# A change to a kernel

A Trainium2 kernel in Tile. Each change is traced through the code before it is run; then its result is given, and at the end why.

## The inputs

From the reference program:

~~~python
D_MODEL = 1024
BATCH = 1
SEQ = 512
DEPTH = 1
CHUNK = 64
N_MIXERS = 3
N_LAYERS_A = len(range(0, DEPTH, N_MIXERS))
N_LAYERS_B = len(range(1, DEPTH, N_MIXERS))
N_LAYERS_C = len(range(2, DEPTH, N_MIXERS))
RMS_EPS = 1e-6
D_FF = 4 * D_MODEL
CONV_W = 4
GDN_DK = 128
GDN_DV = 128
GDN_HEADS = D_MODEL // GDN_DK
GDN_QK = GDN_HEADS * GDN_DK
GDN_V = GDN_HEADS * GDN_DV
GDN_CONV_CH = 2 * GDN_QK + GDN_V
GDN_IN = GDN_CONV_CH + GDN_V + 2 * GDN_HEADS
S5_GROUP = 16
S5_GROUPS = D_MODEL // S5_GROUP
S5_STATE = 64
M2_INNER = 2 * D_MODEL
M2_HEAD_DIM = 64
M2_HEADS = M2_INNER // M2_HEAD_DIM
M2_GROUPS = 8
M2_HPG = M2_HEADS // M2_GROUPS
M2_STATE = 128
M2_BC = M2_GROUPS * M2_STATE
M2_CONV_CH = M2_INNER + 2 * M2_BC
M2_IN = M2_INNER + M2_CONV_CH + M2_HEADS
HEAD_DIM = 64
CONV_HEADS = 4
ATTN_HEADS = 8
SGU_HEADS = 4
CONV_W_2 = CONV_HEADS * HEAD_DIM
ATTN_W = ATTN_HEADS * HEAD_DIM
SGU_W = SGU_HEADS * HEAD_DIM
D_MIX = CONV_W_2 + ATTN_W + SGU_W
CONV_WIDTH = 3
def setup_inputs(seed=0):
    out = dict(first_inputs(seed))
    for name, value in second_inputs(seed + 1).items():
        if name != "x":
            out[name + "_2"] = value
    return out
def setup_inputs(seed=0):
    import zlib
    import numpy as np
    out = dict(_drawn_inputs(seed))
    spreads = {}
    factors = {'norm_mlp_g': 2.73,
     'gdn_o_norm_g': 3.709,
     'q_norm_g_2': 5.472,
     'k_norm_g_2': 7.43,
     'sgu_norm_g_2': 6.456,
     'sgu_b_2': 4.743,
     'norm3_g_2': 35.703}
    for name, (base, spread) in spreads.items():
        noise = np.random.default_rng([zlib.crc32(name.encode()), seed]).standard_normal(out[name].shape)
        drawn = base * np.exp(spread * noise) if base else spread * noise
        out[name] = __import__('jax').numpy.asarray(drawn.astype(out[name].dtype))
    for name, factor in factors.items():
        out[name] = (out[name] * factor).astype(out[name].dtype)
    return out
~~~

## The kernel

This version passes the check below. Parts that the changes do not touch are left out, as marked.

~~~python
from contextlib import ExitStack
import concourse.bass as bass
import concourse.tile as tile
from concourse import mybir
from concourse._compat import with_exitstack
F32 = mybir.dt.float32
R = mybir.dt.float32r
BF16 = mybir.dt.bfloat16
AF = mybir.ActivationFunctionType
ALU = mybir.AluOpType
MUL, ADD, SUB, MAX, MIN = ALU.mult, ALU.add, ALU.subtract, ALU.max, ALU.min
P = 128
T = 512
KD = 8
NH = 8
NC = 4
STEP = 655
MM = 213
TR = 107
US = 6
UM = 5
UK = 3
WR = 2
PACE = 2800
OD = 4500
RD = 2000
HD = 4500
GD = 5500
R0 = 2500
R1 = 7500
RO = 4000
PL = 5
SQ = 2500
OQ = 8000
LAG = 2
MD = 1800
MS = 4000
_SP = [
# ... lines 39 to 45 left out
NSP = _n
class Mix:
    def __init__(self):
        self.now = 0
        self.sides = []
        self.filler = None
    def add(self, gen, delay=0):
        self.sides.append([self.now + delay, len(self.sides), gen])
    def _step(self, s):
        try:
            cost, delay = next(s[2])
        except StopIteration:
            self.sides.remove(s)
            return
        self.now += cost
        s[0] = self.now + delay
    def tick(self, cost):
        self.now += cost
        while self.sides:
            s = min(self.sides, key=lambda s: s[0])
            if s[0] > self.now:
                return
            self._step(s)
    def wait(self):
        s = min(self.sides, key=lambda s: s[0])
        if s[0] > self.now + 200 and self.filler is not None:
            cost = next(self.filler, None)
            if cost is not None:
                self.now += cost
                return
            self.filler = None
        self.now = max(self.now, s[0])
        self._step(s)
    def drain(self):
        while self.sides:
            self.wait()
class Big:
    def __init__(self, pool, name, dt):
        self.pool, self.name, self.dt, self.t = pool, name, dt, [None, None]
    def half(self, i):
        if self.t[i] is None:
            self.t[i] = self.pool.tile([P, 4, T], self.dt, tag="b", name=self.name)
        return self.t[i]
    def __getitem__(self, k):
        return self.half(k // 4)[:, k % 4]
    def chunks(self, k):
        return self[k].rearrange("p (c i) -> p c i", c=NC)
    def group(self, hg, c):
        return self.half(hg)[:, :, c * P:(c + 1) * P]
@with_exitstack
def tile_gdn_then_mix(ctx: ExitStack, tc: tile.TileContext, A: dict, out: bass.AP):
# ... lines 97 to 99 left out
    cst = ctx.enter_context(tc.tile_pool(name="cst", bufs=1))
    wp = ctx.enter_context(tc.tile_pool(name="wp", bufs=2))
    bp = ctx.enter_context(tc.tile_pool(name="bp", bufs=17))
    kp = ctx.enter_context(tc.tile_pool(name="kp", bufs=3))
    up = ctx.enter_context(tc.tile_pool(name="up", bufs=4))
    sp = ctx.enter_context(tc.tile_pool(name="sp", bufs=2))
    psm = ctx.enter_context(tc.tile_pool(name="psm", bufs=2, space=bass.MemoryType.PSUM))
    psg = ctx.enter_context(tc.tile_pool(name="psg", bufs=6, space=bass.MemoryType.PSUM))
    dr = ctx.enter_context(tc.tile_pool(name="dr", bufs=1, space=bass.MemoryType.DRAM))
    mix = Mix()
    def big(name, dt=F32):
        return Big(bp, name, dt)
    def k4(name, dt=F32, shape=(P, 2 * T)):
        return kp.tile(list(shape), dt, tag="k4", name=name)
    def um(name, shape=(P, T)):
        return up.tile(list(shape), F32, tag="um", name=name, bufs=UM)
    def us(name, shape=(P, T)):
        return up.tile(list(shape), F32, tag="us", name=name, bufs=US)
    def uk(name, shape=(P, T)):
        return up.tile(list(shape), F32, tag="uk", name=name, bufs=UK)
    def st(name, shape):
        return sp.tile(list(shape), F32, tag=name, name=name)
    def pmm(shape=(P, T), name="mm"):
        return psm.tile(list(shape), F32, tag="mm", name=name)
    def pg(shape=(P, 4, P), name="pg"):
        return psg.tile(list(shape), F32, tag="g", name=name)
    def f(ap):
        return ap.bitcast(F32)
    def split(src, H, L, scale=1.0, eng=v, pin=False):
        i = s.activation(out=H, in_=src, func=AF.Copy, scale=scale)
        if pin:
            tc.keep_in_program_order(i)
        if isinstance(scale, float):
            eng.tensor_tensor(out=L, in0=src, in1=f(H), op=SUB)
        else:
            v.scalar_tensor_tensor(out=L, in0=src, scalar=scale, in1=f(H), op0=MUL, op1=SUB)
    stores = []
    def wunit(ap, eng=v):
        n = ap.shape[1]
        raw = wp.tile([P, 1024], F32, tag="wr", name="wr", bufs=WR)
        nc.sync.dma_start(out=raw[:, :n], in_=ap)
        while stores:
            nc.sync.dma_start(**stores.pop(0))
        H = wp.tile([P, 1024], R, tag="wh", name="wh")
        L = wp.tile([P, 1024], R, tag="wl", name="wl")
        s.copy(H[:, :n], raw[:, :n])
        eng.tensor_tensor(out=L[:, :n], in0=raw[:, :n], in1=f(H[:, :n]), op=SUB)
        return H, L
    def mm3(ps, wH, wL, xH, xL, first, last):
        pe.matmul(ps, lhsT=wH, rhs=xH, start=first, stop=False)
        pe.matmul(ps, lhsT=wH, rhs=xL, start=False, stop=False)
        pe.matmul(ps, lhsT=wL, rhs=xH, start=False, stop=last)
    def proj(w_ap, xH, xL, order=range(KD), eng=v, ps=None):
        H, L = w_ap if isinstance(w_ap, tuple) else wunit(w_ap, eng)
        ps = pmm() if ps is None else ps
        for i, k in enumerate(order):
            o = slice(k * P, (k + 1) * P)
            mm3(ps, H[:, o], L[:, o], xH[k], xL[k], i == 0, i == KD - 1)
            if i < KD - 1:
                mix.tick(STEP)
        mix.now += STEP
        return ps
    def rsqrt(alloc, m, shape, pin=False):
        y0 = alloc("rs_y", shape)
        ln = s.activation(out=y0, in_=m, func=AF.Ln)
        if pin:
            tc.keep_in_program_order(ln)
        s.activation(out=y0, in_=y0, func=AF.Exp, scale=-0.5)
        t = alloc("rs_t", shape)
        v.tensor_tensor(out=t, in0=y0, in1=y0, op=MUL)
        v.scalar_tensor_tensor(out=t, in0=t, scalar=-0.5, in1=m, op0=MUL, op1=MUL)
        v.scalar_tensor_tensor(out=t, in0=t, scalar=1.5, in1=y0, op0=ADD, op1=MUL)
        return t
    def table(name):
        tc.keep_in_program_order(nc.scalar.preload_act_table_set(name))
    def sq_acc(acc, src, first, scale=1.0, eng=g, pin=False):
        t = acc if first else um("sq")
        i = s.activation(out=t, in_=src, func=AF.Square, scale=scale)
        if pin:
            tc.keep_in_program_order(i)
        if not first:
            eng.tensor_tensor(out=acc, in0=acc, in1=t, op=ADD)
    def row_sums(acc):
        ps = pg((P, NC), "prow")
        for c in range(NC):
            pe.matmul(ps[:, c:c + 1], lhsT=acc[:, c * P:(c + 1) * P], rhs=ones[:, 0:1], start=True, stop=True)
        return ps
    def mean_eps(acc):
        m = st("mn", (P, NC))
        v.tensor_scalar(out=m, in0=row_sums(acc), scalar1=1.0 / 1024, scalar2=1e-6, op0=MUL, op1=ADD)
        return m
    def spread(col):
        ps = pg((P, T), "pspread")
        for c in range(NC):
            pe.matmul(ps[:, c * P:(c + 1) * P], lhsT=col[:, c:c + 1].to_broadcast([P, P]), rhs=ident, start=True, stop=True)
        return ps
    def row_form(ps, lhs, rhs):
        for c in range(NC):
            pe.matmul(ps[32 * c:32 * c + 32], lhsT=lhs(c), rhs=rhs(c), start=True, stop=True)
        return ps
    def mean_rows(acc):
        m = us("m", (P, P))
        ps = row_form(pg((P, P), "prow"), lambda c: ones, lambda c: acc[:, c * P:(c + 1) * P])
        v.tensor_scalar(out=m, in0=ps, scalar1=1.0 / 1024, scalar2=1e-6, op0=MUL, op1=ADD)
        return m
    def over_rows(dst, t, name):
        d = dr.tile([NC, P], F32, name=name)
        nc.sync.dma_start(out=d, in_=t[0:P:32])
        over(dst.rearrange("p (c i) -> p c i", c=NC), d)
    def store(ps, n, name):
        t = sp.tile([n, P], F32, tag="row", name="row", bufs=1)
        s.copy(t, ps)
        d = dr.tile([n, P], F32, name=name)
        nc.sync.dma_start(out=d, in_=t)
        return d
    def over(dst, d):
        n = dst.shape[0]
        nc.sync.dma_start(out=dst, in_=d.unsqueeze(0).to_broadcast([n] + list(d.shape)))
    ones = cst.tile([P, 32], F32, name="ones")
    ident = cst.tile([P, P], F32, name="ident")
    tri = cst.tile([P, P], F32, name="tri")
    prm = cst.tile([P, NSP], F32, name="prm")
    v.memset(ones, 1.0)
    table("natural_log_exp_and_others")
    def par(name, j=0, n=1):
        o, _ = _OFF[name]
        return prm[:, o + j:o + j + n]
    def raw_half(raw, ap, i):
        nc.sync.dma_start(out=raw[:, 512 * i:512 * i + 512], in_=ap[:, 512 * i:512 * i + 512])
    x = big("x")
    cs = A["cst"]
    w0 = [[wp.tile([P, 1024], dt, tag=tag, name=tag, bufs=n) for dt, tag, n in ((F32, "wr", WR), (R, "wh", 2), (R, "wl", 2))] for _ in range(2)]
    wab = us("wab", (P, KD, 32))
    def load_x(k):
        nc.sync.dma_start(out=x[k], in_=A["xT"][:, k])
    def load_w(w, i):
        o = slice(512 * i, 512 * i + 512)
        nc.sync.dma_start(out=w0[w][0][:, o], in_=A["wqkv"][(8, 0)[w]][:, o])
# ... lines 238 to 248 left out
    for k in (5, 6, 7):
        load_x(k)
    nc.sync.dma_start(out=ident, in_=cs[0])
    nc.sync.dma_start(out=tri, in_=cs[1])
    xH, xL = big("xH", R), big("xL", R)
    pab, pk0, pq0, pss = pg((P, T), "pab0"), pg((P, T), "mm"), pg((P, T), "mm"), pg((P, T), "pss0")
    sq = [(um if k < 4 else us)("sq") for k in range(KD)]
    def first(k, w):
        o = slice(k * P, (k + 1) * P)
        mm3((pk0, pq0)[w], w0[w][1][:, o], w0[w][2][:, o], xH[k], xL[k], k == 0, k == KD - 1)
    def first_ab(half):
        for j in range(4):
            k = 4 * half + j
            pe.matmul(pab[32 * j:32 * j + 32], lhsT=wab[:, k], rhs=x[k], start=half == 0, stop=half == 1)
    def first_sq(half):
        for j in range(4):
            pe.matmul(pss[32 * j:32 * j + 32], lhsT=ones, rhs=sq[4 * half + j], start=half == 0, stop=half == 1)
    def square(k):
        if k in (1, 3, 5):
            i = v.tensor_tensor(out=sq[k], in0=x[k], in1=x[k], op=MUL)
        else:
            i = s.activation(out=sq[k], in_=x[k], func=AF.Square)
        tc.keep_in_program_order(i)
    def split_w(w, i):
        o = slice(512 * i, 512 * i + 512)
        r_, H, L = w0[w]
        split(r_[:, o], H[:, o], L[:, o], pin=True)
    for k in range(KD):
        if k in (0, 4):
            split_w(0, k // 4)
        split(x[k], xH[k], xL[k], par("g1", k), pin=True)
        if k in (0, 4):
            split_w(1, k // 4)
# ... lines 282 to 292 left out
    ab, ssr = uk("ab"), uk("ssr")
    s.copy(ssr, pss)
    s.copy(ab, pab)
    sel = cst.tile([P, 32], F32, name="sel")
    v.tensor_reduce(out=sel, in_=ident.rearrange("p (j m) -> p m j", j=4), op=ADD, axis=mybir.AxisListType.X)
    first(4, 1)
    pm = pg((P, NC), "prow")
    for c in range(NC):
        pe.matmul(pm[:, c:c + 1], lhsT=ssr[:, c * P:(c + 1) * P], rhs=sel[:, 0:1], start=True, stop=True)
    m1 = st("mn", (P, NC))
    v.tensor_scalar(out=m1, in0=pm, scalar1=1.0 / 1024, scalar2=1e-6, op0=MUL, op1=ADD)
    r1 = cst.tile([P, NC], F32, name="r1")
    r1B = uk("r1B")
    v.tensor_copy(r1, rsqrt(st, m1, (P, NC)))
    pa = row_form(pg((P, P), "pab"), lambda c: sel, lambda c: ab[:, c * P:(c + 1) * P])
    abr = us("abr", (P, P))
    s.copy(abr, pa)
    first(5, 1)
    first(6, 1)
    s.copy(r1B, spread(r1))
    first(7, 1)
    cw = cst.tile([P, 24, 4], F32, name="cw")
    g.tensor_scalar(out=cw.rearrange("p a b -> p (a b)"), in0=par("conv", 0, 96), scalar1=0.5, scalar2=None, op0=MUL)
    goh = cst.tile([P, 1], F32, name="goh")
    g.tensor_scalar(out=goh, in0=par("go"), scalar1=0.5, scalar2=None, op0=MUL)
    gt = cst.tile([P, NC, NH], F32, name="gt")
    beta = cst.tile([P, NC, NH], F32, name="beta")
    ngt = cst.tile([P, NC, NH], F32, name="ngt")
    ea = cst.tile([P, NH], F32, name="ea")
    s.activation(out=ea, in_=par("alog", 0, NH), func=AF.Exp)
    gate_rows = []
    def gates():
        pt = pg((P, NC, 32), "pab")
        pe.transpose(pt.rearrange("p c m -> p (c m)"), abr, ident)
        a0, a1 = st("a0", (P, NC, NH)), st("a1", (P, NC, NH))
        ptr = us("ptr", (P, NC, 16))
        v.tensor_tensor(out=ptr, in0=pt[:, :, 0:16], in1=r1.unsqueeze(2).to_broadcast([P, NC, 16]), op=MUL)
        v.tensor_tensor(out=a0, in0=ptr[:, :, 0:NH], in1=par("dtb", 0, NH).unsqueeze(1).to_broadcast([P, NC, NH]), op=ADD)
        s.activation(out=beta, in_=ptr[:, :, NH:2 * NH], func=AF.Exp, scale=-1.0)
        s.activation(out=a1, in_=a0, func=AF.Abs)
        s.activation(out=a1, in_=a1, func=AF.Exp, scale=-1.0)
        s.activation(out=a1, in_=a1, func=AF.Ln, bias=1.0)
        v.scalar_tensor_tensor(out=a0, in0=a0, scalar=0.0, in1=a1, op0=MAX, op1=ADD)
        v.tensor_scalar(out=a0, in0=a0, scalar1=-1.0, scalar2=None, op0=MUL)
        v.tensor_tensor(out=gt, in0=a0, in1=ea.unsqueeze(1).to_broadcast([P, NC, NH]), op=MUL)
        v.tensor_scalar(out=beta, in0=beta, scalar1=1.0, scalar2=None, op0=ADD)
        v.reciprocal(out=beta, in_=beta)
        yield 100, GD
        pn = pg((P, NC, NH), "pn")
        pc = pg((NC * NH, P), "pc")
        pe.matmul(pc, lhsT=gt.rearrange("p c h -> p (c h)"), rhs=tri, start=True, stop=True)
        gate_rows.append(store(pc, NC * NH, "cum_d").rearrange("(c h) i -> h c i", h=NH))
        pe.matmul(pn, lhsT=tri, rhs=gt.rearrange("p c h -> p (c h)"), start=True, stop=True)
        v.tensor_scalar(out=ngt, in0=pn, scalar1=-1.0, scalar2=None, op0=MUL)
    kg, qg, kd, QK, N = big("kg"), big("qg"), big("kd"), big("QK"), big("N")
    Nd = bp.tile([P, 32, 32], F32, tag="b", name="Nd")
    ssk = cst.tile([P, NH, NC], F32, name="ssk")
    ssq = cst.tile([P, NH, NC], F32, name="ssq")
    sj = cst.tile([P, NH, NC], F32, name="sj")
    cd = cst.tile([P, NH, NC], F32, name="cd")
    def conv_silu(ps, m, dst=None):
        t = um("t")
        v.tensor_tensor(out=t, in0=ps, in1=r1B, op=MUL)
        u = um("u")
        s.activation(out=u, in_=t, func=AF.Copy, scale=cw[:, m, 3:4])
        for d in (1, 2, 3):
            v.scalar_tensor_tensor(out=u[:, d:], in0=t[:, :T - d], scalar=cw[:, m, 3 - d:4 - d], in1=u[:, d:], op0=MUL, op1=ADD)
        th = t
        s.activation(out=th, in_=u, func=AF.Tanh)
        u4 = u.rearrange("p (c i) -> p c i", c=NC)
        v.scalar_tensor_tensor(out=u4 if dst is None else dst, in0=th.rearrange("p (c i) -> p c i", c=NC), scalar=1.0,
                               in1=u4, op0=ADD, op1=MUL)
        return u4
    def head(h, kq):
        eg = us("eg", (P, NC, P))
        over(eg, gate_rows[0][h])
        yield 0, HD
        E = us("E", (P, NC, P))
        g.affine_select(out=E, in_=eg, pattern=[[0, NC], [1, P]], compare_op=ALU.is_ge, fill=-1e30, base=0, channel_multiplier=-1)
        s.activation(out=eg, in_=eg, func=AF.Exp)
        for c in range(NC):
            s.activation(out=E[:, c], in_=E[:, c], func=AF.Exp, bias=ngt[:, c, h:h + 1])
        g.tensor_copy(cd[:, h], eg[:, :, P - 1])
        yield 0, 200
        pk = pg(name="pk")
        for c in range(NC):
            pe.transpose(pk[:, c], kq[:, c, 0], ident)
        for c in range(NC):
            s.activation(out=st("jk", (P, P)), in_=pk[:, c], func=AF.Square, accum_out=ssk[:, h, c:c + 1])
        for c in range(NC):
            s.activation(out=kd.chunks(h)[:, c], in_=pk[:, c], func=AF.Copy, scale=E[:, c, P - 1:P])
        rk = st("rk", (P, NC))
        v.tensor_scalar(out=rk, in0=ssk[:, h], scalar1=1e-6, scalar2=None, op0=ADD)
        v.reciprocal(out=rk, in_=rk)
        v.tensor_tensor(out=sj[:, h], in0=rk, in1=beta[:, :, h], op=MUL)
        v.tensor_tensor(out=kg.chunks(h), in0=kq[:, :, 0], in1=eg, op=MUL)
        yield 4 * TR, 300
        pq = pg(name="pq")
        for c in range(NC):
            pe.transpose(pq[:, c], kq[:, c, 1], ident)
        for c in range(NC):
            s.activation(out=st("jk", (P, P)), in_=pq[:, c], func=AF.Square, accum_out=ssq[:, h, c:c + 1])
        v.tensor_tensor(out=qg.chunks(h), in0=kq[:, :, 1], in1=eg, op=MUL)
        yield 4 * TR, 300
        for half in range(2):
            pM = pg((P, 2, 2, P), "pM")
            for cc in range(2):
                c = 2 * half + cc
                pe.matmul(pM[:, cc], lhsT=kq[:, c, 0], rhs=kq[:, c], start=True, stop=True)
            for cc in range(2):
                c = 2 * half + cc
                v.scalar_tensor_tensor(out=N.chunks(h)[:, c], in0=pM[:, cc, 0], scalar=sj[:, h, c:c + 1], in1=E[:, c], op0=MUL, op1=MUL)
            v.tensor_tensor(out=QK.chunks(h)[:, 2 * half:2 * half + 2], in0=pM[:, :, 1], in1=E[:, 2 * half:2 * half + 2], op=MUL)
            if not half:
                yield 4 * MM, 300
        if h % 4 == 3:
            Nh = N.half(h // 4).rearrange("p h (c i) -> p (h c) i", c=NC)
            for b in range(4):
                q = slice(32 * b, 32 * b + 32)
                (s.copy if h == 7 else g.tensor_copy)(Nd[q, 4 * h - 12:4 * h + 4], Nh[q, :, q])
        yield 4 * MM, 0
    kq = k4("kq", shape=(P, NC, 2, P))
    mix.add(gates(), 0)
    mix.tick(0)
    conv_silu(pk0, 8, kq[:, :, 0])
    conv_silu(pq0, 0, kq[:, :, 1])
    mix.add(head(0, kq), 6500)
    for h in range(1, NH):
        kq = k4("kq", shape=(P, NC, 2, P))
        conv_silu(proj(A["wqkv"][8 + h], xH, xL), 8 + h, kq[:, :, 0])
        mix.tick(0)
        conv_silu(proj(A["wqkv"][h], xH, xL), h, kq[:, :, 1])
        mix.tick(0)
        mix.add(head(h, kq), 0)
        mix.tick(0)
    G_d = dr.tile([NH, P, T], F32, name="G_d")
    def gate(h):
        ps = proj(A["wgate"][h], xH, xL)
        z = um("z")
        v.tensor_tensor(out=z, in0=ps, in1=r1B, op=MUL)
        G = um("G")
        s.activation(out=G, in_=z, func=AF.Tanh, scale=0.5)
        v.scalar_tensor_tensor(out=G, in0=G, scalar=1.0, in1=z, op0=ADD, op1=MUL)
        stores.append(dict(out=G_d[h], in_=G))
        mix.tick(0)
    gate(0)
    gate(1)
    mix.drain()
    Z = k4("Z", shape=(P, 32, 32))
    Xd = k4("Xd", shape=(P, 32, 32))
    X = big("X")
    g.memset(Xd, 0.0)
    g.memset(Xd.rearrange("p a b -> p (a b)")[:, 0:1024:33], 1.0)
    for i in range(2):
        g.memset(X.half(i), 0.0)
    v.transpose(out=Z, in_=Nd.rearrange("p t i -> p i t"))
    for m in range(31, 0, -1):
        w = 32 - m
        t = us("bs", (P, 256))[:, 0:m * w].rearrange("p (a b) -> p a b", b=w)
        v.tensor_tensor(out=t, in0=Z[:, m, 0:m].unsqueeze(2).to_broadcast([P, m, w]),
                        in1=Xd[:, m, m:32].unsqueeze(1).to_broadcast([P, m, w]), op=MUL)
        v.tensor_tensor(out=Xd[:, 0:m, m:32], in0=Xd[:, 0:m, m:32], in1=t, op=SUB)
    for h in range(2, NH):
        gate(h)
    sk = cst.tile([P, NH, NC], F32, name="sk")
    ske = st("a0", (P, NH, NC))
    v.tensor_scalar(out=ske, in0=ssk, scalar1=1e-6, scalar2=None, op0=ADD)
    rsk = rsqrt(st, ske, (P, NH, NC))
    v.tensor_tensor(out=sk, in0=ske, in1=rsk, op=MUL)
    V = big("V")
    def v_side(h, vT):
        pv = pg(name="pv")
        for c in range(NC):
            pe.transpose(pv[:, c], vT[:, c], ident)
        v.tensor_tensor(out=V.chunks(h), in0=pv, in1=sk[:, h].unsqueeze(2).to_broadcast([P, NC, P]), op=MUL)
        yield 4 * TR, 0
    def merge(h):
        Xh, Nh = X.chunks(h), N.chunks(h)
        def quarter(a, b):
            return slice(32 * (2 * a + b), 32 * (2 * a + b) + 32)
        pq = [pg((P, NC, 32), "pq2") for _ in range(2)]
        for a in range(2):
            for c in range(NC):
                pe.matmul(pq[a][quarter(a, 1), c], lhsT=Nh[quarter(a, 0), c, quarter(a, 1)], rhs=XT[quarter(a, 0), NC * h + c], start=True, stop=True)
        Q = us("Q", (P, NC, 32))
        s.copy(Q[quarter(0, 1)], pq[0][quarter(0, 1)])
        v.tensor_copy(Q[quarter(1, 1)], pq[1][quarter(1, 1)])
        yield 4 * TR, MD
        px = [pg((P, NC, 32), "px") for _ in range(2)]
        for a in range(2):
            for c in range(NC):
                pe.matmul(px[a][quarter(a, 0), c], lhsT=Q[quarter(a, 1), c], rhs=XD[quarter(a, 1), NC * h + c], start=True, stop=True)
        s.activation(out=Xh[quarter(0, 0), :, quarter(0, 1)], in_=px[0][quarter(0, 0)], func=AF.Copy, scale=-1.0)
        v.tensor_scalar(out=Xh[quarter(1, 0), :, quarter(1, 1)], in0=px[1][quarter(1, 0)], scalar1=-1.0, scalar2=None, op0=MUL)
        yield 4 * TR, MD
        py = pg((64, NC, 64), "py")
        for c in range(NC):
            pe.transpose(py[:, c], Xh[0:64, c, 0:64], ident[0:64, 0:64])
        Y = us("Y", (64, NC, 64))
        s.copy(Y, py)
        yield 2 * TR, 800
        pp = pg((P, NC, 64), "pp")
        for c in range(NC):
            pe.matmul(pp[64:, c], lhsT=Nh[0:64, c, 64:], rhs=Y[:, c], start=True, stop=True)
        Pt = us("Pt", (P, NC, 64))
        s.copy(Pt[64:], pp[64:])
        yield 4 * 112, 800
        px = pg((64, NC, 64), "px")
        for c in range(NC):
            pe.matmul(px[:, c], lhsT=Pt[64:, c], rhs=Xh[64:, c, 64:], start=True, stop=True)
        s.activation(out=Xh[0:64, :, 64:], in_=px, func=AF.Copy, scale=-1.0)
        yield 4 * 112, 0
    def merges(hs):
        for h in hs:
            yield from merge(h)
    po_done = []
    pp_d = dr.tile([KD, P, T], F32, name="pp_d")
    def ple_load():
        pHL = bp.tile([P, 4, T], R, tag="b", name="pHL")
        for k in range(2):
            praw = us("praw")
            nc.sync.dma_start(out=praw, in_=A["pT"][:, k])
            split(praw, pHL[:, k], pHL[:, 2 + k])
        return pHL
    def ple(pHL):
        for m in range(KD):
            if m % 4 == 0:
                H, L = wunit(A["wple"][m // 4])
                yield 0
            ps = pg((P, T), "mm") if len(po_done) == 2 * NC else pmm()
            for k in range(2):
                o = ((m % 4) * 2 + k) * P
                mm3(ps, H[:, o:o + P], L[:, o:o + P], pHL[:, k], pHL[:, 2 + k], k == 0, k == 1)
                if k == 0:
                    yield STEP
            t = um("ppo")
            (v.tensor_copy if m % 2 else s.copy)(t, ps)
            nc.sync.dma_start(out=pp_d[m], in_=t)
            yield STEP
    XD, XT = k4("XD", shape=(P, 32, 32)), k4("XT", shape=(P, 32, 32))
    def inverse_blocks():
        v.transpose(out=XT.rearrange("p t j -> p j t"), in_=Xd)
        v.transpose(out=XD.rearrange("p t i -> p i t"), in_=Xd.rearrange("p j i -> p i j"))
        for i in range(2):
            Xh = X.half(i).rearrange("p h (c i) -> p (h c) i", c=NC)
            for b in range(4):
                q = slice(32 * b, 32 * b + 32)
                j = s.copy(Xh[q, :, q], XD[q, 16 * i:16 * i + 16])
                if i + b == 0:
                    tc.keep_in_program_order(j)
    for h in range(NH):
        w = wunit(A["wqkv"][16 + h])
        if h == 0:
            inverse_blocks()
        vT = conv_silu(proj(w, xH, xL), 16 + h)
        mix.tick(0)
        mix.add(v_side(h, vT), 6500)
        if h == 0:
            for i in range(2):
                mix.add(merges(range(i, NH, 2)), MS + 3000 * i)
        if h == PL:
            filler = ple(ple_load())
    next(filler)
    mix.filler = filler
    S = k4("S", shape=(P, NH, P))
    yH, yL = big("yH", R), big("yL", R)
    sso = cst.tile([P, NH, NC], F32, name="sso")
    sqe = cst.tile([P, NH, NC], F32, name="sqe")
    g.tensor_scalar(out=sqe, in0=ssq, scalar1=1e-6, scalar2=1.28e-4, op0=ADD, op1=MUL)
    def rec_out(c, hg, po):
        hs = slice(4 * hg, 4 * hg + 4)
        Gt = um("Gt", (P, 4, P))
        nc.sync.dma_start(out=Gt, in_=G_d[hs, :, c * P:(c + 1) * P].rearrange("h p i -> p h i"))
        for j in range(4):
            s.activation(out=st("jk", (P, P)), in_=po[:, j], func=AF.Square, accum_out=sso[:, 4 * hg + j, c:c + 1])
        mo = st("mo", (P, 4))
        v.scalar_tensor_tensor(out=mo, in0=sso[:, hs, c], scalar=1.0 / P, in1=sqe[:, hs, c], op0=MUL, op1=ADD)
        ro = rsqrt(st, mo, (P, 4))
        on = um("on", (P, 4, P))
        for j in range(4):
            s.activation(out=on[:, j], in_=po[:, j], func=AF.Copy, scale=ro[:, j:j + 1])
        yield 0, RO if c else RO + 1500
        pt = pg(name="pt")
        for j in range(4):
            pe.transpose(pt[:, j], on[:, j], ident)
        yt = Gt
        v.scalar_tensor_tensor(out=yt, in0=pt, scalar=goh, in1=Gt, op0=MUL, op1=MUL)
        split(yt, yH.group(hg, c), yL.group(hg, c))
        yield 4 * TR, 0
    def rec(hg):
        hs = slice(4 * hg, 4 * hg + 4)
        h4 = list(enumerate(range(4 * hg, 4 * hg + 4)))
        for c in range(NC):
            po = pg((P, 4, P), "po")
            if c:
                pr = pg(name="pr")
                for j, h in h4:
                    pe.matmul(pr[:, j], lhsT=kg.chunks(h)[:, c], rhs=S[:, h], start=True, stop=True)
                Rt = us("Rt", (P, 4, P))
                v.tensor_tensor(out=Rt, in0=V.group(hg, c), in1=pr, op=SUB)
                yield 4 * MM, 900
            else:
                Rt = V.group(hg, c)
            py = pg(name="pyy")
            for j, h in h4:
                pe.matmul(py[:, j], lhsT=X.chunks(h)[:, c], rhs=Rt[:, j], start=True, stop=True)
            y = us("y", (P, 4, P))
            v.tensor_tensor(out=y, in0=py, in1=sj[:, hs, c:c + 1].to_broadcast([P, 4, P]), op=MUL)
            yield 4 * MM, 900
            if c < NC - 1:
                pS = pg(name="pS")
                for j, h in h4:
                    pe.matmul(pS[:, j], lhsT=kd.chunks(h)[:, c], rhs=y[:, j], start=True, stop=True)
            for j, h in h4:
                if c:
                    pe.matmul(po[:, j], lhsT=qg.chunks(h)[:, c], rhs=S[:, h], start=True, stop=False)
                pe.matmul(po[:, j], lhsT=QK.chunks(h)[:, c], rhs=y[:, j], start=not c, stop=True)
            if c < NC - 1:
                if c:
                    for j, h in h4:
                        v.scalar_tensor_tensor(out=S[:, h], in0=S[:, h], scalar=cd[:, h, c:c + 1], in1=pS[:, j], op0=MUL, op1=ADD)
                else:
                    s.copy(S[:, hs], pS)
            po_done.append(c)
            mix.add(rec_out(c, hg, po), 100)
            yield (12 if 0 < c < 3 else 8) * MM, 600 if c else 1200
    def recs():
        table("natural_log_exp_and_others")
        yield 0, 0
        yield from rec(1)
    mix.add(rec(0), R0)
    mix.add(recs(), R1)
    while len(po_done) < 2 * NC:
        mix.wait()
    h = big("h")
    for k in range(0, KD, 2):
        nc.sync.dma_start(out=h.half(k // 4)[:, k % 4:k % 4 + 2], in_=A["xT"][:, k:k + 2])
    xH, xL = big("x1H", R), big("x1L", R)
    acc = uk("acc")
    for cost in mix.filler or ():
        mix.now += cost
    mix.filler = None
    head2 = [(wunit(A["wo"][m]), pmm()) for m in range(2)]
    def out_half(m, i):
        (H, L), ps = head2[m]
        t = slice(256 * i, 256 * i + 256)
        for k in range(KD):
            o = slice(k * P, (k + 1) * P)
            mm3(ps[:, t], H[:, o], L[:, o], yH[k][:, t], yL[k][:, t], k == 0, k == KD - 1)
            mix.tick(STEP // 2)
# ... lines 643 to 645 left out
    for m in range(KD):
        if m < 2:
            out_half(m, 1)
            ps = head2[m][1]
        else:
            ps = proj(A["wo"][m], yH, yL)
        v.tensor_tensor(out=h[m], in0=h[m], in1=ps, op=ADD)
# ... lines 653 to 655 left out
    def mlp(acc, xH, xL, w1, w2, final):
        def norm():
            m_ = mean_rows(acc)
            v.reciprocal(out=m_, in_=m_)
            over_rows(rr, m_, f"rr_d{len(rr_n)}")
            rr_n.append(0)
            yield 300, 0
        rr = uk("rr")
        mix.add(norm(), 8000)
        for half in range(2):
            fH = [big("fH", R) for _ in range(2)]
            fL = [big("fL", R) for _ in range(2)]
            for j in range(16):
                ps = proj(w1[16 * half + j], xH, xL)
                mix.tick(0)
                t = um("t")
# ... lines 672 to 675 left out
            for m in range(KD):
                ps = pmm()
                for q in range(2):
                    H, L = wunit(w2[4 * m + 2 * half + q])
# ... lines 680 to 684 left out
                v.tensor_tensor(out=t, in0=ps, in1=rr, op=MUL)
                (v if half else g).tensor_tensor(out=h[m], in0=h[m], in1=t, op=ADD)
                if half:
                    final(m)
    gfga = cst.tile([P, KD], F32, name="gfga")
# ... lines 690 to 692 left out
    def final1(m):
        e = v if m > 5 else g
        sq_acc(aA, h[m], m == 0, eng=e)
        sq_acc(aB, h[m], m == 0, scale=par("gf", m), eng=e)
        split(h[m], uH[m], uL[m], gfga[:, m:m + 1])
    mlp(acc, xH, xL, A["w1"], A["w2"], final1)
    rcB = uk("rcB")
    rfB = us("rfB")
    rct = cst.tile([P, NC], F32, name="rct")
    def norms():
        m1 = mean_rows(aA)
        ps = row_form(pg((P, P), "prow"), lambda c: ones, lambda c: aB[:, c * P:(c + 1) * P])
        W = us("W", (P, 4, P))
        rfr, m2, rcr = W[:, 0], W[:, 1], W[:, 2]
        v.tensor_copy(rfr, rsqrt(us, m1, (P, P)))
        v.tensor_tensor(out=m2, in0=ps, in1=rfr, op=MUL)
        v.scalar_tensor_tensor(out=m2, in0=m2, scalar=1.0 / 1024, in1=rfr, op0=MUL, op1=MUL)
        v.tensor_scalar(out=m2, in0=m2, scalar1=1e-6, scalar2=None, op0=ADD)
        v.tensor_tensor(out=rcr, in0=rfr, in1=rsqrt(us, m2, (P, P)), op=MUL)
        v.scalar_tensor_tensor(out=epsR, in0=m1, scalar=1e-6, in1=m2, op0=MUL, op1=MUL)
        over_rows(rcB, rcr, "rc_d")
        over_rows(rfB, rfr, "rf_d")
        yield
        ps = pg((P, P), "prc")
        pe.transpose(ps, rcr, ident)
        v.tensor_copy(rct, ps[:, 0:P:32])
        yield
    def scale_h():
        for m in range(KD):
            v.scalar_tensor_tensor(out=h[m], in0=h[m], scalar=par("gf", m), in1=rfB, op0=MUL, op1=MUL)
            yield 0, 3000
    sga, sgb = (bp.tile([P, 2048], F32, tag="b", name="sgc") for _ in range(2))
# ... lines 725 to 730 left out
    eye16, msk16 = cst.tile([P, P], BF16, name="eye16"), cst.tile([P, P], BF16, name="msk16")
    g.tensor_copy(eye16, ident)
    g.tensor_scalar(out=msk16, in0=tri, scalar1=-1e30, scalar2=None, op0=MUL)
    qg8 = cst.tile([P, 1], F32, name="qg8")
# ... lines 735 to 737 left out
    Vt = bp.tile([P, NC, T], F32, tag="b", name="Vt")
# ... lines 739 to 741 left out
    def token_major(units, n, kper, fin, hook=lambda u, i: None):
        pv = [pmm((P, n), "ptm") if n == T and c < 2 else pg((P, n), "ptm") for c in range(NC)]
        for u, ap in enumerate(units):
            H, L = wunit(ap)
            last = n == T and u == len(units) - 1
            for i in range(kper * NC):
                kk, c = (i % kper, i // kper) if last else (i // NC, (i + 2) % NC)
                k = u * kper + kk
                cs_ = slice(c * P, (c + 1) * P)
# ... lines 751 to 758 left out
    def cv_done(c, ps):
        s.activation(out=cv[:, c], in_=ps, func=AF.Gelu, scale=rct[:, c:c + 1])
    def v_done(c, ps):
        if c % 2:
            s.activation(out=Vt[:, c], in_=ps, func=AF.Copy, scale=rct[:, c:c + 1])
        else:
            v.tensor_scalar(out=Vt[:, c], in0=ps, scalar1=rct[:, c:c + 1], scalar2=None, op0=MUL)
    def sgu():
# ... lines 767 to 770 left out
        v.tensor_scalar(out=vm, in0=vm, scalar1=1.0 / 64, scalar2=1e-6, op0=MUL, op1=ADD)
        vr = rsqrt(st, vm, (P, 16), True)
        g.tensor_tensor(out=vn.rearrange("p (a e) -> p a e", e=64), in0=cvf.rearrange("p (a e) -> p a e", e=64),
                        in1=vr.unsqueeze(2).to_broadcast([P, 16, 64]), op=MUL)
# ... lines 775 to 777 left out
        for pr in range(2):
            psv = pg(name="psv")
            for c in range(NC):
                for j in range(2):
                    hd = 2 * pr + j
                    pe.matmul(psv[64 * j:64 * j + 64, c], lhsT=vn4[:, c, 64 * hd:64 * hd + 64], rhs=wsT[:, hd], start=True, stop=True)
            t = us("t", (P, NC, P))
            v.tensor_tensor(out=t, in0=psv, in1=bB[:, pr].unsqueeze(1).to_broadcast([P, NC, P]), op=ADD)
            tf = t.rearrange("p c i -> p (c i)")
# ... lines 787 to 789 left out
    def qk_norm(hp, qk, pcs):
        yield 0, SQ
        pss = pg((P, 2, P), "pss")
        for w in range(2):
            row_form(pss[:, w], lambda c: bd[:, 48:80], lambda c: qk[:, w, c * P:(c + 1) * P])
        mq = us("mq", (P, 2, P))
        v.scalar_tensor_tensor(out=mq, in0=pss, scalar=1.0 / 64, in1=epsR.unsqueeze(1).to_broadcast([P, 2, P]), op0=MUL, op1=ADD)
        rq = rsqrt(us, mq, (P, 2, P))
        d = dr.tile([NC, 2, 2, P], F32, name=f"rq_d{hp}")
        nc.sync.dma_start(out=d.rearrange("c e w i -> (c e) w i"), in_=rq[0:P:16])
# ... lines 800 to 809 left out
    def scores(hp, b2):
        q, k = ready[hp]
        if b2 == 0:
            wTs[hp] = [bp.tile([P, NC, T], F32, tag="b", name="wT") for _ in range(2)]
        pzs = [pg((P, T), "pz") for _ in range(2)]
        n = 0
        for qb in banks[b2]:
            w = (qb + 1) * P
            for e in range(2):
                rows = slice(64 * e, 64 * e + 64)
                pe.matmul(pzs[e][:, n:n + w], lhsT=q[rows, qb * P:qb * P + P], rhs=k[rows, 0:w], start=True, stop=False)
            for e in range(2):
                pe.matmul(pzs[e][:, n + w - P:n + w], lhsT=eye16, rhs=msk16, start=False, stop=True)
            n += w
        fly = []
        for e in range(2):
            pz = pzs[e][:, 0:n]
            a = us("a")[:, 0:n]
            s.activation(out=a, in_=pz, func=AF.Abs)
            s.activation(out=a, in_=a, func=AF.Exp, scale=-1.0)
            s.activation(out=a, in_=a, func=AF.Ln, bias=1.0)
            v.scalar_tensor_tensor(out=a, in0=pz, scalar=0.0, in1=a, op0=MAX, op1=ADD)
            v.tensor_tensor_scan(out=a[:, ::-1], data0=rst[b2 == 1][:, 0:n], data1=a[:, ::-1], initial=0.0, op0=MUL, op1=ADD)
            v.tensor_tensor(out=a, in0=pz, in1=a, op=SUB)
            s.activation(out=a, in_=a, func=AF.Exp)
            fly.append((hp, b2, e, a, n))
        return fly
    def weights(hp, b2, e, a, n):
        pt = pg(name="pwt")
        for j in range(n // P):
            pe.transpose(pt[:, j], a[:, j * P:(j + 1) * P], ident)
        j = 0
        for qb in banks[b2]:
            (s.copy if e else v.tensor_copy)(wTs[hp][e][:, 0:qb + 1, qb * P:(qb + 1) * P], pt[:, j:j + qb + 1])
            j += qb + 1
    def attn_out(hp):
        while "V" not in done:
            yield 0, 1000
        po = pg((P, T), "po2")
        for kb in range(NC):
# ... lines 850 to 853 left out
            if kb == 0:
                yield 8 * TR, 0
        s.copy(yH[2 + hp], po)
        v.tensor_tensor(out=yL[2 + hp], in0=po, in1=f(yH[2 + hp]), op=SUB)
        yield 8 * TR, 0
    def attend():
        seq = [(hp, b2, e) for hp in range(4) for b2 in range(3) for e in range(2)]
        fly = []
        for i in range(len(seq) + LAG):
            cost = 0
            if i < len(seq) and seq[i][2] == 0:
                hp, b2 = seq[i][:2]
                if b2 == 0:
                    while hp not in ready:
                        yield 0, 500
                    yield 0, RD
                fly += scores(*seq[i][:2])
                cost += fly[-1][-1] * 5 // 3
            if i >= LAG:
# ... lines 873 to 875 left out
                if w[1:3] == (2, 1):
                    mix.add(attn_out(w[0]), OD)
            yield cost, max(PACE - cost, 300)
    def conv_part(m):
# ... lines 880 to 887 left out
        y = um("yc")
        s.activation(out=y, in_=t, func=AF.Copy, scale=par("conv2", 3 * m + 2))
        for d in (1, 2):
            v.scalar_tensor_tensor(out=y[:, d:], in0=t[:, :T - d], scalar=par("conv2", 3 * m + 2 - d), in1=y[:, d:], op0=MUL, op1=ADD)
# ... lines 892 to 896 left out
    def qk_pair(hp):
        qk = k4("qk", shape=(P, 2, T))
        pcs = []
        for w in range(2):
            ps = proj(A["win2"][8 + 2 * hp + w], uH, uL)
            pc = um("pc")
            s.copy(pc, ps)
            s.activation(out=qk[:, w], in_=ps, func=AF.Square)
            pcs.append(pc)
            mix.tick(0)
        mix.add(qk_norm(hp, qk, pcs), 0)
    nrm = norms()
    token_major([A["wcv"][i] for i in range(2)], 256, 4, cv_done, lambda u, i: next(nrm) if (u, i) in ((0, 10), (1, 11)) else None)
    for m in range(2):
        ps = proj(A["win2"][m], uH, uL)
# ... lines 912 to 916 left out
    sg = sgu()
    mix.add(sg, next(sg)[1])
    mix.add(scale_h(), 0)
    mix.add(attend())
    qk_pair(0)
    qk_pair(1)
    token_major([A["wv"][i] for i in range(4)], 512, 2, v_done)
    done.add("V")
    qk_pair(2)
    qk_pair(3)
# ... lines 927 to 938 left out
    def final2(m):
        sq_acc(a3, h[m], m == 0, eng=v if m > 5 else g)
        split(h[m], uH[m], uL[m], par("g3", m))
    mlp(acc, xH, xL, A["w3"], A["w4"], final2)
    r3 = uk("r3")
    def norm3():
        over_rows(r3, rsqrt(us, mean_rows(a3), (P, P)), "r3_d")
        yield 300, 0
    mix.add(norm3(), 3000)
    for m in range(KD):
        pp = us("pp")
        nc.sync.dma_start(out=pp, in_=pp_d[m])
        t = um("t")
        def embed(cols, ps):
            v.tensor_tensor(out=t[:, cols], in0=ps, in1=r3[:, cols], op=MUL)
            s.activation(out=t[:, cols], in_=t[:, cols], func=AF.Sigmoid)
            v.tensor_tensor(out=t[:, cols], in0=t[:, cols], in1=pp[:, cols], op=MUL)
            v.tensor_tensor(out=t[:, cols], in0=t[:, cols], in1=h[m][:, cols], op=ADD)
            nc.sync.dma_start(out=out[:, m, cols], in_=t[:, cols])
# ... lines 958 to 962 left out
        H, L = wunit(A["wg"][m])
# ... lines 964 to 969 left out
def prep(inputs):
    import numpy as np
    def a(n):
        return np.asarray(inputs[n])
    def fm(x):
        d = x.shape[1]
        return np.ascontiguousarray(x.T.reshape(d // P, P, -1).transpose(1, 0, 2))
    def wt(w, kg=KD):
        K, M = w.shape
        nk, nm = K // P, M // P
        t = w.reshape(nk // kg, kg, P, nm, P).transpose(3, 0, 2, 1, 4)
        return np.ascontiguousarray(t.reshape(nm * (nk // kg), P, kg * P))
    def col(x):
        return x.reshape(-1, P).T
    w_in = a("gdn_w_in")[0]
    wple = a("w_ple_proj_2")[0]
    A = {
# ... lines 987 to 1010 left out
    gv = np.tile(a("sgu_norm_g_2")[0], (P, 1))
# ... lines 1012 to 1018 left out
    prm = {
# ... lines 1020 to 1026 left out
        "qg": np.tile(a("q_norm_g_2")[0], 2)[:, None],
        "kg": np.tile(a("k_norm_g_2")[0], 2)[:, None],
        "g2": col(a("norm2_g_2")[0]),
        "g3": col(a("norm3_g_2")[0]),
        "alog": np.tile(a("gdn_a_log")[0], (P, 1)),
        "dtb": np.tile(a("gdn_dt_bias")[0], (P, 1)),
# ... lines 1033 to 1040 left out
def kernel(**inputs):
# ... lines 1042 to 1044 left out
    A = prep(inputs)
    nc = bacc.Bacc("TRN2", target_bir_lowering=False, num_devices=1)
    aps = {n: nc.dram_tensor(f"in_{n}", a.shape, mybir.dt.from_np(a.dtype), kind="ExternalInput").ap() for n, a in A.items()}
    out = nc.dram_tensor("out_0", (P, KD, T), F32, kind="ExternalOutput").ap()
# ... lines 1049 to 1054 left out
~~~

## The check

Each version is built for the chip and then run in the instruction-level simulator with its race detector on. The run must end, and the outputs must be finite and agree with the reference within bounds. A version can fail by a data race, a semaphore race, a deadlock, NaN or inf, wrong values, a read of memory that it has not written, or a refusal by the build. The simulator fills memory that was never written with NaN and refuses most reads of bytes that still belong to an earlier tile. Tile gives a tile its slot at its first write; tiles of one tag take their slots in the order in which the code first writes them, while other ready work may be reordered; a deadlock over slots is found when the kernel is built. The race detector takes semaphore waits and drains, with what follows from them, as order. Queue order serves between TensorE's matmuls and transposes, except in the row-tile case below; on another engine it does not order a compute instruction's write after an earlier compute instruction's read, whatever the distance. It also counts as data races, when nothing orders them, two engines on one PSUM bank and 32-partition quadrant, reads included; two matmuls from different row tiles of one tiling mode into one bank and quadrant; and two Pool instructions in which different Q7 cores both read or both write the same 16 partitions, the cores being counted from each operand's start partition. A wait on an engine's compute instruction covers its earlier compute instructions. Most reads of SBUF or PSUM bytes last written under another tensor's name are refused, padding included.

## Change 1, to the kernel above

~~~diff
--- before.py
+++ after.py
@@ -386,7 +386,7 @@
         v.reciprocal(out=rk, in_=rk)
         v.tensor_tensor(out=sj[:, h], in0=rk, in1=beta[:, :, h], op=MUL)
         v.tensor_tensor(out=kg.chunks(h), in0=kq[:, :, 0], in1=eg, op=MUL)
-        yield 4 * TR, 300
+        yield 4 * TR, 2600
         pq = pg(name="pq")
         for c in range(NC):
             pe.transpose(pq[:, c], kq[:, c, 1], ident)
@@ -460,51 +460,59 @@
     rsk = rsqrt(st, ske, (P, NH, NC))
     v.tensor_tensor(out=sk, in0=ske, in1=rsk, op=MUL)
     V = big("V")
+    made = [0, 0]
     def v_side(h, vT):
         pv = pg(name="pv")
         for c in range(NC):
             pe.transpose(pv[:, c], vT[:, c], ident)
         v.tensor_tensor(out=V.chunks(h), in0=pv, in1=sk[:, h].unsqueeze(2).to_broadcast([P, NC, P]), op=MUL)
+        made[h // 4] += 1
         yield 4 * TR, 0
-    def merge(h):
-        Xh, Nh = X.chunks(h), N.chunks(h)
+    def merge(hg):
+        Xg = X.half(hg).rearrange("p h (c i) -> p (h c) i", c=NC)
+        Ng = N.half(hg).rearrange("p h (c i) -> p (h c) i", c=NC)
         def quarter(a, b):
             return slice(32 * (2 * a + b), 32 * (2 * a + b) + 32)
-        pq = [pg((P, NC, 32), "pq2") for _ in range(2)]
-        for a in range(2):
-            for c in range(NC):
-                pe.matmul(pq[a][quarter(a, 1), c], lhsT=Nh[quarter(a, 0), c, quarter(a, 1)], rhs=XT[quarter(a, 0), NC * h + c], start=True, stop=True)
-        Q = us("Q", (P, NC, 32))
+        pq = [pg((P, 16, 32), "pq2") for _ in range(2)]
+        for n in range(16):
+            for a in range(2):
+                pe.matmul(pq[a][quarter(a, 1), n], lhsT=Ng[quarter(a, 0), n, quarter(a, 1)], rhs=XT[quarter(a, 0), 16 * hg + n], start=True, stop=True)
+        Q = us("Q", (P, 16, 32))
         s.copy(Q[quarter(0, 1)], pq[0][quarter(0, 1)])
         v.tensor_copy(Q[quarter(1, 1)], pq[1][quarter(1, 1)])
-        yield 4 * TR, MD
-        px = [pg((P, NC, 32), "px") for _ in range(2)]
-        for a in range(2):
-            for c in range(NC):
-                pe.matmul(px[a][quarter(a, 0), c], lhsT=Q[quarter(a, 1), c], rhs=XD[quarter(a, 1), NC * h + c], start=True, stop=True)
-        s.activation(out=Xh[quarter(0, 0), :, quarter(0, 1)], in_=px[0][quarter(0, 0)], func=AF.Copy, scale=-1.0)
-        v.tensor_scalar(out=Xh[quarter(1, 0), :, quarter(1, 1)], in0=px[1][quarter(1, 0)], scalar1=-1.0, scalar2=None, op0=MUL)
-        yield 4 * TR, MD
-        py = pg((64, NC, 64), "py")
-        for c in range(NC):
-            pe.transpose(py[:, c], Xh[0:64, c, 0:64], ident[0:64, 0:64])
-        Y = us("Y", (64, NC, 64))
-        s.copy(Y, py)
-        yield 2 * TR, 800
-        pp = pg((P, NC, 64), "pp")
-        for c in range(NC):
-            pe.matmul(pp[64:, c], lhsT=Nh[0:64, c, 64:], rhs=Y[:, c], start=True, stop=True)
-        Pt = us("Pt", (P, NC, 64))
-        s.copy(Pt[64:], pp[64:])
-        yield 4 * 112, 800
-        px = pg((64, NC, 64), "px")
-        for c in range(NC):
-            pe.matmul(px[:, c], lhsT=Pt[64:, c], rhs=Xh[64:, c, 64:], start=True, stop=True)
-        s.activation(out=Xh[0:64, :, 64:], in_=px, func=AF.Copy, scale=-1.0)
-        yield 4 * 112, 0
-    def merges(hs):
-        for h in hs:
-            yield from merge(h)
+        yield 16 * TR, MD
+        px = [pg((P, 16, 32), "px") for _ in range(2)]
+        for n in range(16):
+            for a in range(2):
+                pe.matmul(px[a][quarter(a, 0), n], lhsT=Q[quarter(a, 1), n], rhs=XD[quarter(a, 1), 16 * hg + n], start=True, stop=True)
+        s.activation(out=Xg[quarter(0, 0), :, quarter(0, 1)], in_=px[0][quarter(0, 0)], func=AF.Copy, scale=-1.0)
+        v.tensor_scalar(out=Xg[quarter(1, 0), :, quarter(1, 1)], in0=px[1][quarter(1, 0)], scalar1=-1.0, scalar2=None, op0=MUL)
+        yield 16 * TR, MD
+        Y, Pt = [], []
+        for i in range(2):
+            py = pg((64, 8, 64), "py")
+            for n in range(8):
+                pe.transpose(py[:, n], Xg[0:64, 8 * i + n, 0:64], ident[0:64, 0:64])
+            Y.append(us("Y", (64, 8, 64)))
+            (v.tensor_copy if i else s.copy)(Y[i], py)
+        yield 8 * TR, MD
+        for i in range(2):
+            pp = pg((P, 8, 64), "pp")
+            for n in range(8):
+                pe.matmul(pp[64:, n], lhsT=Ng[0:64, 8 * i + n, 64:], rhs=Y[i][:, n], start=True, stop=True)
+            Pt.append(us("Pt", (P, 8, 64)))
+            (v.tensor_copy if i else s.copy)(Pt[i][64:], pp[64:])
+        yield 16 * 160, MD
+        for i in range(2):
+            px = pg((64, 8, 64), "px")
+            for n in range(8):
+                pe.matmul(px[:, n], lhsT=Pt[i][64:, n], rhs=Xg[64:, 8 * i + n, 64:], start=True, stop=True)
+            if i:
+                v.tensor_scalar(out=Xg[0:64, 8:, 64:], in0=px, scalar1=-1.0, scalar2=None, op0=MUL)
+            else:
+                s.activation(out=Xg[0:64, 0:8, 64:], in_=px, func=AF.Copy, scale=-1.0)
+        made[hg] += 1
+        yield 16 * 160, 0
     po_done = []
     pp_d = dr.tile([KD, P, T], F32, name="pp_d")
     def ple_load():
@@ -537,7 +545,8 @@
             Xh = X.half(i).rearrange("p h (c i) -> p (h c) i", c=NC)
             for b in range(4):
                 q = slice(32 * b, 32 * b + 32)
-                j = s.copy(Xh[q, :, q], XD[q, 16 * i:16 * i + 16])
+                put = g.tensor_copy if i else (s.copy, v.tensor_copy)[b % 2]
+                j = put(Xh[q, :, q], XD[q, 16 * i:16 * i + 16])
                 if i + b == 0:
                     tc.keep_in_program_order(j)
     for h in range(NH):
@@ -546,10 +555,10 @@
             inverse_blocks()
         vT = conv_silu(proj(w, xH, xL), 16 + h)
         mix.tick(0)
-        mix.add(v_side(h, vT), 6500)
+        mix.add(v_side(h, vT), 8500)
         if h == 0:
             for i in range(2):
-                mix.add(merges(range(i, NH, 2)), MS + 3000 * i)
+                mix.add(merge(i), MS + 5000 * i)
         if h == PL:
             filler = ple(ple_load())
     next(filler)
@@ -580,6 +589,8 @@
         split(yt, yH.group(hg, c), yL.group(hg, c))
         yield 4 * TR, 0
     def rec(hg):
+        while made[hg] < 5:
+            yield 0, 300
         hs = slice(4 * hg, 4 * hg + 4)
         h4 = list(enumerate(range(4 * hg, 4 * hg + 4)))
         for c in range(NC):
~~~

### Trace

1. The diff in order.
 - `head`: delay after the `kg` write 300 -> 2600; holds `eg`, `E` (tag us, 6) and `kq` (tag k4, 3) longer.
 - `made = [0, 0]`; `v_side` adds 1 to `made[h // 4]`.
 - `merge(hg)` replaces `merge(h)`/`merges`: 16 blocks per step; PSUM tag g, us tiles `Q`, `Y` x2, `Pt` x2; writes `X.half(hg)`.
 - `inverse_blocks`: diagonal copies go to ACT/DVE for half 0, Pool for half 1.
 - `v_side` delay 6500 -> 8500 (holds `vT`, tag um, 5); two `merge(i)` sides at 4000 and 9000.
 - `rec(hg)` polls until `made[hg]` is 5.

2. Head delay: can four `kq` be live? A head takes 4500 + 200 + 3028 + 728 + 1152 = 9608. Head 0 starts at 6500 and ends near 16100. `kq` 1 is first written at 5240, `kq` 2 at 15720, `kq` 3 at 26200, so at most three are live, in 3 slots. Heads 0 and 1 overlap from 10480: `eg` and `E` twice, 4 of 6 us slots. Later heads start 10480 apart, longer than 9608. `mix.drain()` finishes head 7 before `Z` is made. `gates` finishes its second step near 5600, before head 0 reads `gate_rows[0]` at 6500.

3. PSUM sizes. `pq`, `px` (P,16,32): 16*32*4 = 2048 bytes, one bank. `py`, `pp`, second `px` (…,8,64): 8*64*4 = 2048. Each is written and evacuated in the same generator step, so at most two g slots of six are added at a point of the program.

4. Does the a-inside-n loop put two row tiles in one bank? For n = 0, a = 0: `lhsT=Ng[0:32, 0, 32:64]`, output `pq[0][32:64]`. a = 1: rows 64:96, output `pq[1][96:128]`. n = 15 is the same with column block 15. Row tile 0 only ever writes `pq[0]`, row tile 64 only `pq[1]`; separate live tiles are separate banks. `px`: rows 32:64 -> `px[0][0:32]`, rows 96:128 -> `px[1][64:96]`, again split. Stages 3 to 5 each use a single row range. Every matmul is a closed group with `start=True`, and the Trainium skill's PSUM page says that `first_mm` clears bits, not data, so neighbouring columns keep their values.

5. Evacuations: ACT reads `pq[0]`, DVE `pq[1]`; ACT `py`/`pp`/`px` for i = 0, DVE for i = 1. Different banks, so no shared bank and quadrant. Only written quadrants are read: `pq[0][32:64]`, `px[0][0:32]`, `pp[64:]`. `Q` rows 32:64 and 96:128 are written and are the only rows that the second matmuls read. `Pt[i][64:]` likewise.

6. Indices. `X.half(hg)` flattened gives n = 4*(h%4) + c, and `XT[..., 16*hg + n]` equals the former `NC*h + c`: h = 5, c = 2 gives 16 + 6 = 22 = 4*5 + 2. In the last stage i = 1 writes `Xg[0:64, 8:, 64:]`, 8 blocks, against `px` (64,8,64). The algebra is the old one. `Y` is read as `Y[i][:, n]` on 64 partitions, matching `Ng[0:64, 8*i+n, 64:]`; `Pt[i][64:, n]` matches `Xg[64:, 8*i+n, 64:]`.

7. us slots. Per merge, at most `Y[0]`, `Y[1]` and then `Pt[0]`, `Pt[1]`. Worst mix: the other merge holds two `Y`; this one has `Y[1]`, `Pt[0]`, `Pt[1]`: five of six. Merge 0 ends near 4000 + 14040, merge 1 near 9000 + 14040 plus costs, before `praw` at h = 5 (about 26200) and `rec`. No cycle.

8. Tag b, 17 slots. At `V` half 1, near 20960 + 8500: xH, xL 4, kg/qg/kd/QK 8, X 2, V half 0 1, pHL 1 = 16. `N` half 1 is last read in merge 1's stage 4, near 18.7k plus costs, so `V` half 1 makes 17. In rec: 8 + X 2 + V 2 + pHL 1 + yH, yL 4 = 17. This is looser than with the old merges.

9. um slots: does the 8500 delay strand `vT`? `vT` 0 is made at 0, `vT` 1 at 5240, `v_side(0)` runs near 8500, `vT` 2 at 10480. At a conv the live set is one pending `vT`, `t`, `u`, with at most one more pending: 4 of 5. After the loop: `vT` 7 until 8500, `Gt` and `on` of `rec_out(0, 0)`, and `ppo`: 4. `rec(1)` cannot start before `v_side(7)`, so its `Gt`, `on` come later: 4 + `ppo` = 5. A chain's `rec_out` waits at most 5500, its c steps are over 6000 apart.

10. Can the poll loop for ever? `made[0]` receives 4 from `v_side(0..3)` and 1 from `merge(0)`, `made[1]` the same from 4..7 and `merge(1)`: each reaches 5. `mix.wait()` takes the earliest side and advances `now`; a poll costs 300 of delay, so the others come due. Each increment is made in the same step that emits the last write, before the yield, so `rec` is emitted after the V and X writes. `table` in `recs` is emitted before the poll; the later merge/V steps need only Copy, which every set holds.

11. `inverse_blocks`, Pool. `g.memset(X.half(1), 0.0)` starts at partition 0, so cores 2, 3 write partitions 32:64. `g.tensor_copy(Xh[32:64, :, 32:64], ...)` counts cores from 32, so cores 0, 1 write the same partitions. Is this a race? The GPSIMD page says that consecutive Pool instructions are no barrier between cores and asks for a wait on the producer's semaphore. Both writes name the same tile `X.half(1)` with overlapping bytes, so Tile records a write-after-write dependency and derives the wait from it. The copy's other wait, on DVE's `v.transpose` for `XD`, does not cover the memset. The four Pool copies are on disjoint partitions. Pool reads and writes SBUF only, F32 to F32: legal.

12. ACT and DVE copies into half 0 follow the Pool memset across engines and write disjoint quadrants; the merge matmuls follow them by tracked reads. `j` for i + b = 0 is the ACT copy, as before.

13. Weighing. Slots, banks, indices and the poll close. The riskiest new access is the Pool copy over the Pool memset of `X.half(1)` from a different start partition; it closes on the tracked overlap of one tile. A data race there is the remaining possibility; the forecast is a pass.

Verdict before the run: it passes the check (chance of passing: 80 in 100).

### Result

The version passed the check. It also gave the right result on a Trainium2 chip.

## Why change 1 passed

A near version read memory that it had not written, or went out of bounds:

~~~text
RuntimeError: Attempt to read data for sbuf tensor V_2384 (id: 363) accessed memory that's potentially conflicting with
  - N_1011 (line 87, id: 176)
~~~

From that version to this one:

~~~diff
--- before.py
+++ after.py
@@ -461,4 +461,5 @@
     v.tensor_tensor(out=sk, in0=ske, in1=rsk, op=MUL)
     V = big("V")
+    made = [0, 0]
     def v_side(h, vT):
         pv = pg(name="pv")
@@ -466,4 +467,5 @@
             pe.transpose(pv[:, c], vT[:, c], ident)
         v.tensor_tensor(out=V.chunks(h), in0=pv, in1=sk[:, h].unsqueeze(2).to_broadcast([P, NC, P]), op=MUL)
+        made[h // 4] += 1
         yield 4 * TR, 0
     def merge(hg):
@@ -510,4 +512,5 @@
             else:
                 s.activation(out=Xg[0:64, 0:8, 64:], in_=px, func=AF.Copy, scale=-1.0)
+        made[hg] += 1
         yield 16 * 160, 0
     po_done = []
@@ -587,4 +590,6 @@
         yield 4 * TR, 0
     def rec(hg):
+        while made[hg] < 5:
+            yield 0, 300
         hs = slice(4 * hg, 4 * hg + 4)
         h4 = list(enumerate(range(4 * hg, 4 * hg + 4)))
~~~

The change delays `v_side(h, vT)` to 8500, while `mix.add(recs(), R1)` still uses 7500, and both are counted from almost the same `now`, since `v_side(7)` is added last in the loop just before `recs()`. By due time alone, `rec(1)` is therefore likely to come first. For c = 0 it takes `Rt = V.group(hg, c)`, a slice over all four heads of `V.half(1)`, and feeds it to the `pyy` matmuls.

Emission order is the order in which Tile sees accesses. If the read is emitted before the write of `V.chunks(7)`, no dependency exists on that write, and the head 7 part of the tile still holds the previous user's bytes.

The near version differs only by the counter and fails this way: a read of `V_2384` meets bytes of `N_1011`, a tile of the same tag `b`. The message names the tensors; that the half is 1 and the reader `rec(1)` is likely.

Here `while made[hg] < 5` holds each `rec` back. The count reaches 5 only after four `v_side` steps and one `merge(hg)`, and each adds its one in the step that emits its last write, so every read of V and X follows its write in the program. The rule, from the task's check, is that most reads of SBUF or PSUM bytes last written under another tensor's name are refused.

The trace in hindsight. Step 10 decided it: `made[1]` needs four `v_side` steps and one merge, and each increment sits beside the write it stands for. Step 9 also used it, with "rec(1) cannot start before `v_side(7)`". 

Step 13 ranks the Pool copy over the memset of `X.half(1)` as riskiest. The near run shows that the early V read was the closer danger, and the trace never set 8500 against `R1` = 7500.

The result settles the slot estimates of steps 2 and 7 to 9 for the build and, through the race detector, step 11's reliance on a tracked dependency between the two Pool writes. The separate chip run gave the right result. No step of weight rested on left-out lines.

To carry over. When a change alters the delay of a generator that writes a tile, compare its new due time with that of every generator that reads the tile, and look for a condition that keeps the read emitted after all the writes.
